# A change to a kernel

A Trainium2 kernel in raw Bass. Each change is traced through the code before it is run; then its result is given, and at the end why.

## The inputs

From the reference program:

~~~python
D_MODEL = 1024
BATCH = 1
SEQ = 512
DEPTH = 1
CHUNK = 64
NORM_EPS = 1e-6
N_HEADS_A = 4
HEAD_DIM_A = 128
KEY_DIM_A = N_HEADS_A * HEAD_DIM_A
VAL_DIM_A = N_HEADS_A * HEAD_DIM_A
CONV_WIDTH = 4
CONV_DIM = 2 * KEY_DIM_A + VAL_DIM_A
N_Q_HEADS_B = 8
N_KV_HEADS_B = 2
GQA_GROUP = N_Q_HEADS_B // N_KV_HEADS_B
HEAD_DIM_B = 64
Q_DIM_B = N_Q_HEADS_B * HEAD_DIM_B
KV_DIM_B = N_KV_HEADS_B * HEAD_DIM_B
WINDOW = 128
WINDOW_CHUNKS = WINDOW // CHUNK
IN_PROJ_WIDTHS = (CONV_DIM, VAL_DIM_A, N_HEADS_A, N_HEADS_A, Q_DIM_B, KV_DIM_B, KV_DIM_B, D_MODEL, D_MODEL)
IN_PROJ_DIM = sum(IN_PROJ_WIDTHS)
N_EXPERT_GROUPS = 4
EXPERTS_PER_GROUP = 4
N_EXPERTS = N_EXPERT_GROUPS * EXPERTS_PER_GROUP
TOP_K_IN_GROUP = 2
D_FF_EXPERT = 256
kernel_name = "hybrid_deltanet_swa_hmoe_block"
_drawn_inputs = setup_inputs
def setup_inputs(seed: int = 0) -> dict:
    key = jax.random.key(seed)
    ks = jax.random.split(key, 20)
    f32 = jnp.float32
    L = DEPTH
    def dense(k, shape, fan_in):
        return jax.random.normal(k, shape, f32) * fan_in ** -0.5
    def gain(k, shape):
        return 1.0 + 0.02 * jax.random.normal(k, shape, f32)
    dt = jnp.exp(jax.random.uniform(ks[5], (L, N_HEADS_A), f32, jnp.log(1e-3), jnp.log(1e-1)))
    return {
        "x": jax.random.normal(ks[0], (BATCH, SEQ, D_MODEL), f32),
        "norm_mix_w": gain(ks[1], (L, D_MODEL)),
        "w_in": dense(ks[2], (L, D_MODEL, IN_PROJ_DIM), D_MODEL),
        "conv_w": dense(ks[3], (L, CONV_WIDTH, CONV_DIM), CONV_WIDTH),
        "a_log": jnp.log(jax.random.uniform(ks[4], (L, N_HEADS_A), f32, 1.0, 16.0)),
        "dt_bias": dt + jnp.log(-jnp.expm1(-dt)),
        "delta_norm_w": gain(ks[6], (L, HEAD_DIM_A)),
        "sinks": 0.5 * jax.random.normal(ks[7], (L, N_Q_HEADS_B), f32),
        "w_out_a": dense(ks[8], (L, VAL_DIM_A, D_MODEL), VAL_DIM_A),
        "w_out_b": dense(ks[9], (L, Q_DIM_B, D_MODEL), Q_DIM_B),
        "w_out": dense(ks[10], (L, D_MODEL, D_MODEL), D_MODEL),
        "norm_ffn_w": gain(ks[11], (L, D_MODEL)),
        "w_router_group": dense(ks[12], (L, D_MODEL, N_EXPERT_GROUPS), D_MODEL),
        "b_router_group": 0.01 * jax.random.normal(ks[13], (L, N_EXPERT_GROUPS), f32),
        "w_router_expert": dense(ks[14], (L, D_MODEL, N_EXPERTS), D_MODEL),
        "b_router_expert": 0.01 * jax.random.normal(ks[15], (L, N_EXPERTS), f32),
        "w_gate": dense(ks[16], (L, N_EXPERTS, D_MODEL, D_FF_EXPERT), D_MODEL),
        "w_up": dense(ks[17], (L, N_EXPERTS, D_MODEL, D_FF_EXPERT), D_MODEL),
        "w_down": dense(ks[18], (L, N_EXPERTS, D_FF_EXPERT, D_MODEL), D_FF_EXPERT),
        "norm_final_w": gain(ks[19], (D_MODEL,)),
    }
def setup_inputs(seed=0):
    import zlib
    import numpy as np
    out = dict(_drawn_inputs(seed))
    spreads = {}
    factors = {'norm_mix_w': 2.678,
     'delta_norm_w': 12.297,
     'sinks': 64.0,
     'b_router_group': 54.081,
     'b_router_expert': 38.696,
     'norm_final_w': 8.067,
     'norm_ffn_w': 8.0}
    for name, (base, spread) in spreads.items():
        noise = np.random.default_rng([zlib.crc32(name.encode()), seed]).standard_normal(out[name].shape)
        drawn = base * np.exp(spread * noise) if base else spread * noise
        out[name] = __import__('jax').numpy.asarray(drawn.astype(out[name].dtype))
    for name, factor in factors.items():
        out[name] = (out[name] * factor).astype(out[name].dtype)
    return out
~~~

## The kernel

This version passes the check below. Parts that the changes do not touch are left out, as marked.

~~~python
from contextlib import ExitStack
import numpy as np
import concourse.bass as bass
from concourse import mybir
F32 = mybir.dt.float32
F32R = mybir.dt.float32r
ALU = mybir.AluOpType
ACT = mybir.ActivationFunctionType
AX = mybir.AxisListType
P = 128
D = 1024
S = 512
KT = D // P
TT = S // P
# ... lines 15 to 21 left out
GRP = HB // KVB
# ... lines 23 to 45 left out
BLOCK = 32
HALF = BLOCK // 2
# ... lines 48 to 51 left out
UNITS = NE + OVER
SEQ = [0, 1, 2, 3]
for _i in range(5):
# ... lines 55 to 60 stand in the diff
EMPTY = 8192.0
def build(nc, a, out):
    ctx = ExitStack()
    cursor = [16512]
    def at(name, shape, dt, offset):
        return nc.alloc_sbuf_tensor_at(name, shape, dt, offset=offset)
# ... lines 67 to 70 left out
    def new(name, shape, dt=F32):
        return at(name, shape, dt, region(int(np.prod(shape[1:])) * 4))
    with ctx:
        def sem(name):
            return ctx.enter_context(nc.semaphore(name))
# ... lines 76 to 79 left out
        r_h = region(4 * 2 * KT * S)
# ... lines 81 to 84 left out
        r_main = region(4 * 2 * KT * S)
# ... lines 86 to 88 left out
        r_b = region(4 * (6 * S))
# ... lines 90 to 92 left out
        r_tmp = region(4 * 3584)
# ... lines 94 to 96 left out
        r_o = region(4 * TT * D + 64)
        ob_hi = at("oB_hi", [P, 4, S], F32R, r_o)
        ob_lo = at("oB_lo", [P, 4, S], F32R, r_o + 4 * 4 * S)
        y = at("y_T", [P, TT, D], F32, r_x)
        xpad = [at(f"conv_in{i}", [P, S + 8], F32, r_o + i * 4 * (S + 8)) for i in range(2)]
        cacc = [at(f"conv_acc{i}", [P, S], F32, r_o + 4160 + i * 4 * S) for i in range(2)]
        v_f = cacc[0]
        front = [at(f"row_sums{i}", [P, HA, P], F32, o) for i, o in enumerate((r_o + 8256, r_o + 10304, r_tmp, r_tmp + 2048))]
# ... lines 105 to 111 stand in the diff
        ba_hi, ba_lo = ba_hl[:, :, 0:8], ba_hl[:, :, 8:16]
        ba_t = at("ba_T", [P, TT, 8], F32, r_tmp + 5376)
        ba_f = at("ba_F", [16, S], F32, r_tmp + 6144)
        ga1 = at("decay_in", [P, TT, HA], F32, r_tmp + 5504)
        ga2 = at("decay_abs", [P, TT, HA], F32, r_tmp + 5568)
# ... lines 117 to 129 left out
        sub_t = at("sub_product", [P, BLOCK, HALF], F32, r_g + 22528)
# ... lines 131 to 139 left out
        ffn_raw = 16512
        eraw = [at(f"ew_raw{i}", [P, UH], F32, (r_g if i < 6 else r_b) + 4096 * (i % 6)) for i in range(EXPERT_RING)]
        gu_at = (r_main, ffn_raw)
# ... lines 143 to 153 left out
        ot = [at(f"unit_out{i}", [P, D], F32, r_h + 8192 + 4096 * i) for i in range(2)]
        xs_hi = [at(f"unit_in_hi{i}", [P, KT, P], F32R, r_h + 16384 + 8192 * i) for i in range(2)]
        xs_lo = [at(f"unit_in_lo{i}", [P, KT, P], F32R, r_h + 20480 + 8192 * i) for i in range(2)]
        eg = at("gate_silu", [P, FF], F32, r_b + 8192)
        ea = [at(f"hidden_T{i}", [P, FF], F32, r_b + 9216 + 1024 * i) for i in range(2)]
        ea_hi = at("hidden_hi", [P, 2, P], F32R, r_tmp + 12288)
# ... lines 160 to 167 stand in the diff
            o = rt_at[0]
            rt_at[0] += (int(np.prod(shape[1:])) * 4 + 31) // 32 * 32
            return at(name, shape, dt, o)
        lg = rt("router_logits", [P, TT, NG + NE])
        gmx, gsm, gp = rt("group_max", [P, TT]), rt("group_sum", [P, TT]), rt("group_prob", [P, TT])
        gex, gkey, goh = rt("group_exp", [P, TT, NG]), rt("group_key", [P, TT, NG]), rt("group_onehot", [P, TT, NG])
        kmx = rt("key_max", [P, TT])
# ... lines 175 to 181 stand in the diff
        qs = rt("rank_shifted", [P, TT * NE])
        qm = rt("rank_of_chosen", [P, NE, TT], BF16)
        cnt, ovn, ends, obase = (rt(n_, [P, NE]) for n_ in ("tokens_of_expert", "extra_units", "extra_ends", "extra_base"))
        over = rt("count_over", [P, NE, 3])
        eprev = rt("extra_prefix", [P, NE, NE])
# ... lines 187 to 195 left out
        ident = new("ident", [P, P])
# ... lines 197 to 206 left out
        ssq = new("sum_squares", [P, TT])
# ... lines 208 to 227 left out
        before = new("earlier_tokens", [P, P])
        before_b = at("earlier_tokens_b", [P, P], BF16, region(2 * P))
        ones_b = at("ones_b", [P, P], BF16, region(2 * P))
        row_i = new("index_row_i", [P, P], I32)
# ... lines 232 to 238 left out
        ovid = [at(f"extra_token_codes{k}", [P, TT, 4], BF16, region(TT * 4 * 2)) for k in range(2)]
        wix = new("extra_weight_rows", [P, OVER, 4], I32)
# ... lines 241 to 246 stand in the diff
        x_in = [sem(f"x_in{t}") for t in range(TT)]
        small_in = sem("small_in")
# ... lines 249 to 282 left out
        ssq2, t_scaled, tt_ps, hf_act, hf_dve = sem("ssq2"), sem("ffn_scaled"), sem("ffn_F_ps"), sem("ffn_F_even"), sem("ffn_F_odd")
# ... lines 284 to 287 left out
        hot_done, ids_ps, ids_done = sem("rank_onehot_done"), sem("row_codes_ps"), sem("row_index_done")
        xg_in = [sem(f"unit_tokens_in{i}") for i in range(2)]
        ot_out = [sem(f"unit_rows_out{i}") for i in range(2)]
# ... lines 291 to 293 left out
        xt_ps, xs_hi_done, xs_lo_done = sem("unit_in_ps"), sem("unit_in_hi_done"), sem("unit_in_lo_done")
        gu_ps, gsilu, hid_done, hidt_ps = sem("gate_up_ps"), sem("gate_silu_done"), sem("hidden_done"), sem("hidden_F_ps")
        hid_hi, hid_lo, dn_ps, ot_done = sem("hidden_hi_done"), sem("hidden_lo_done"), sem("down_ps"), sem("unit_out_done")
        pair_in = [sem(f"expert_rows_in{t}") for t in range(TT)]
        tok_added = sem("y_added")
# ... lines 299 to 311 stand in the diff
            if u < 6:
                c0 = P * CONV_ORDER[2 * u]
# ... lines 314 to 340 left out
        def bc_mid(ap, n):
            return ap.unsqueeze(1).broadcast_to([ap.shape[0], n, ap.shape[1]])
        def bc_last(ap, n):
            return ap.unsqueeze(2).broadcast_to([ap.shape[0], ap.shape[1], n])
# ... lines 345 to 350 left out
        EARLY = 5
# ... lines 352 to 362 left out
        def out_count(n_, kh, t=TT - 1):
# ... lines 364 to 390 left out
        def down_banks(u):
            return (2, 3) if u == UNITS - 1 else (5, 6)
        def raw_sem(u, slot):
            return eraw_in[slot] if SEQ[u] < NE else extra_in[slot // 2]
        def place(kind, u, half=1):
# ... lines 396 to 402 left out
            return n % EXPERT_RING, (16 if SEQ[u] < NE else 32) * LOADS[n], n + 1
        def halves(gu, kind):
# ... lines 405 to 410 stand in the diff
        weight_rows = [w.rearrange("e (r k) f -> (e r) (k f)", k=KT // 2) for w in (a["w_gate"][0], a["w_up"][0])]
        weight_rows.append(a["w_down"][0].rearrange("e r d -> (e r) d"))
        kv_ = lambda r: r[:, :].rearrange("p (k n) -> p k n", k=KT)
        low_hbm = nc.dram_tensor("chunk_low_hbm", (P // BLOCK * TT * HA, BLOCK * BLOCK), F32)
# ... lines 415 to 426 left out
        def _(sp):
            for t in range(TT):
                sp.dma_start(x[:, t, :], a["x"][0, t * P:(t + 1) * P, :]).then_inc(x_in[t], 16)
            for u in range(UNITS_PRE):
# ... lines 431 to 433 left out
                for dst, src in unit_sources(u):
                    if u == 0:
# ... lines 436 to 441 stand in the diff
                        bs = slice(BLOCK * b, BLOCK * (b + 1))
                        sp.dma_start(low_hbm[TT * HA * b:TT * HA * (b + 1), :].rearrange("c (i j) -> i c j", i=BLOCK),
# ... lines 444 to 462 left out
                if u == 1:
# ... lines 464 to 470 left out
                    for t in range(TT):
                        sp.dma_start(inv_hbm[:, HA * t:HA * (t + 1), :],
                                     sub_t[:, :, :].rearrange("p i c -> p (i c)").rearrange("p (h c) -> p h c", h=HA)).then_inc(scratch_out, 16)
            sp.wait_ge(mul_done, 16)
            sp.dma_start(y[:, :, :], a["x"][0].rearrange("(t p) d -> p t d", p=P)).then_inc(x2_in, 16)
            sp.dma_start(nfin[:, :], a["norm_final_w"].rearrange("(o d) -> o d", o=1).to_broadcast([P, D])).then_inc(x2_in, 16)
            sp.dma_start(nffn[:, :], a["norm_ffn_w"].to_broadcast([P, D])).then_inc(x2_in, 16)
            def load(kind, u):
                if SEQ[u] >= NE:
                    return
                for half in range(2):
                    slot, _, count = place(kind, u, half)
# ... lines 483 to 490 left out
            for t in range(TT):
                if t < TT - 1:
                    sp.wait_ge(t_scaled, t + 1)
                else:
                    sp.wait_ge(choice_exp, ROW_SCALED)
                sp.dma_start(h_rows[t * P:(t + 1) * P, :], tx[t][:, :]).then_inc(rows_out, 16)
            for u in range(1, UNITS - 1):
                load(KIND_G, u + 1)
                load(KIND_D, u - 1)
# ... lines 500 to 511 stand in the diff
            sp.wait_ge(stored, 16 * TT)
        @block.gpsimd
        def _(pool):
            n = [0]
            def link(ins):
# ... lines 517 to 522 stand in the diff
            nc.gpsimd.memset(ones[:, :], 1.0)
            link(nc.gpsimd.memset(tri[:, :], 1.0))
# ... lines 525 to 528 left out
            nc.gpsimd.tensor_scalar(negm[:, :], tri[:, :], -1.0, -NEG, ALU.add, ALU.mult).then_inc(pool_set, 1)
# ... lines 530 to 552 left out
            nc.gpsimd.iota(row_i[:, :], pattern=[[1, P]], base=-255, channel_multiplier=0).then_inc(pool_set, 1)
            nc.gpsimd.memset(sub_t[:, :, :], 0.0).then_inc(pool_set, 1)
            link(nc.gpsimd.memset(sub_x[:, :, :], 0.0))
            for half in range(2):
                x_ = sub_x[64 * half:64 * half + 64, :, :]
# ... lines 558 to 563 stand in the diff
                link(nc.gpsimd.tensor_tensor(sub_t[:, j + 1:, :], sub_l[:, j + 1:, j:j + 1].broadcast_to(w),
                                             sub_x[:, j:j + 1, :].broadcast_to(w), ALU.mult))
                ins = nc.gpsimd.tensor_tensor(sub_x[:, j + 1:, :], sub_x[:, j + 1:, :], sub_t[:, j + 1:, :], ALU.subtract)
# ... lines 567 to 570 left out
            def fetch(u):
                c = SEQ[u]
                pool.wait_ge(ids_done, 1 + batch_of(c))
                if u >= 2:
                    pool.wait_ge(xt_ps, u - 1)
                nc.gpsimd.indirect_dma_start(
                    out=xg[u % 2][:, :], out_offset=None, in_=h_rows[:, :],
                    in_offset=bass.IndirectOffsetOnAxis(ap=ridx[:, c, 1:2], axis=0),
                    bounds_check=S - 1, oob_is_err=False).then_inc(xg_in[u % 2], 16)
            def load_extra(kind, u):
# ... lines 581 to 583 left out
                pool.wait_ge(choice_step, EXPERTS_KNOWN)
                for half in range(2):
                    slot, _, count = place(kind, u, half)
                    pool.wait_ge(elo_done, count - EXPERT_RING)
                    c = 2 * (kind == KIND_D) + half
                    nc.gpsimd.indirect_dma_start(
                        out=eraw[slot][:, :], out_offset=None, in_=weight_rows[kind],
                        in_offset=bass.IndirectOffsetOnAxis(ap=wix[:, x_, c:c + 1], axis=0),
# ... lines 592 to 599 stand in the diff
                    bounds_check=2 * S - 1, oob_is_err=False).then_inc(ot_out[u % 2], 16)
            pool.wait_ge(rows_out, 16 * TT)
            for u in range(4):
                fetch(u)
            for u in range(UNITS):
                load_extra(KIND_G, u + 4)
# ... lines 606 to 613 stand in the diff
            def link(ins):
                n[0] += 1
                ins.then_inc(act_step, 1)
                act.wait_ge(act_step, n[0])
            def split_hi(u):
# ... lines 619 to 621 left out
                act.activation(whi[u % RING][:, :], raw[u % RING][:, :], ACT.Copy).then_inc(hi_done, 1)
# ... lines 623 to 628 left out
            for t in range(TT):
                act.wait_ge(x_in[t], 16)
                link(act.activation(junk[:, :], x[:, t, :], ACT.Square, accum_out=ssq[:, t:t + 1]))
                act.activation(rst[:, t:t + 1], ssq[:, t:t + 1], ACT.Sqrt, scale=1.0 / D, bias=epsb[:, :]).then_inc(ssq_done, 1)
            act.wait_ge(first_in, 16)
            act.activation(kv_(whi[0])[:, 0:KT // 2, 0:P], kv_(raw[0])[:, 0:KT // 2, 0:P], ACT.Copy).then_inc(first_hi, 1)
            act.wait_ge(cols_done, 1)
            for k in range(KT):
                if k == KT // 2:
                    act.wait_ge(raw_in[0], raw_value(0))
                    act.activation(kv_(whi[0])[:, KT // 2:, 0:P], kv_(raw[0])[:, KT // 2:, 0:P], ACT.Copy).then_inc(hi_done, 1)
                act.wait_ge(ht_ps, k + 1)
                act.activation(h_hi[:, k, :], ps[k][:, :], ACT.Copy, scale=cols[:, k:k + 1]).then_inc(ht_hi, 1)
            act.activation(kv_(whi[0])[:, :, P:], kv_(raw[0])[:, :, P:], ACT.Copy).then_inc(hi_done, 1)
            act.wait_ge(small_in, 96)
            act.activation(ba_hi[:, :, :], ba_raw[:, :, :], ACT.Copy).then_inc(ba_hi_done, 1)
# ... lines 645 to 648 left out
            def square_sums(q):
                for t in range(TT):
# ... lines 651 to 653 left out
                    for h in range(HA):
                        ins = act.activation(sq_kq[:, h, :], bank4(turn_bank(t, q))[:, h, :], ACT.Square,
                                             accum_out=(ssq_q if q else ssk)[:, t, h:h + 1])
                    ins.then_inc(kqs_done, 1)
            def decay_exps(t):
                act.wait_ge(dec_in, t + 1)
                act.activation(dec_l[t % 2][:, :, :], dec_l[t % 2][:, :, :], ACT.Exp, scale=-1.0).then_inc(dec_done, 1)
                act.activation(kq[:, t, :, :], kq[:, t, :, :], ACT.Exp).then_inc(dec_done, 1)
                act.activation(front[t][:, :, :], bank4(2 + t % 2), ACT.Exp).then_inc(dec_done, 1)
            for i in range(ITEMS):
                act.wait_ge(proj_ps, i + 1)
                if i < CONV_ITEMS:
# ... lines 666 to 668 left out
                    act.activation(xpad[i % 2][:, 3:3 + S], ps[i % 2][:, :], ACT.Copy).then_inc(proj_evac, 1)
                elif i < 16:
                    act.activation(qb[:, i - 12, :], ps[i % 2][:, :], ACT.Copy).then_inc(proj_evac, 1)
                elif i == 16:
                    act.activation(kb[:, :], ps[i % 2][:, :], ACT.Copy).then_inc(proj_evac, 1)
# ... lines 674 to 704 left out
            def probs_exp(a_):
                c0, b = CHUNK if a_ >= 2 else P, a_ % 2
                act.wait_ge(max_done, a_ + 1)
                for h in range(GRP):
                    act.activation(pb[b][:, h, c0:], pb[b][:, h, c0:], ACT.Exp, bias=nmx[b][:, h:h + 1],
                                   accum_out=sms[b][:, h:h + 1])
# ... lines 711 to 792 left out
            def split_expert(kind, u):
                if kind == KIND_D:
                    if u == UNITS - 1:
                        act.wait_ge(gu_ps, u)
                    elif u:
                        act.wait_ge(dn_ps, u)
                    dst = [down_home(u)[0][:, h, :] for h in range(2)]
                else:
                    if u >= 2:
                        act.wait_ge(gu_ps, u - 1)
                    dst = halves(gu_hi[u % 2], kind)
                for half in range(2):
                    slot, arrived, _ = place(kind, u, half)
                    act.wait_ge(raw_sem(u, slot), arrived)
                    act.activation(dst[half], eraw[slot][:, :], ACT.Copy).then_inc(ehi_done, 1)
            for t in range(TT):
# ... lines 809 to 812 left out
                act.wait_ge(tt_ps, t + 1)
                act.activation(hf[0][:, :, t * P:(t + 1) * P], bank4(4 + t % 3), ACT.Copy).then_inc(hf_act, 1)
            def last_features(half):
                for k in range(4):
                    ins = act.activation(last_f[:, 4 * half + k, :], hf[half][:, k, S - P:], ACT.Copy,
                                         scale=cols[:, 57 + 4 * half + k:58 + 4 * half + k])
# ... lines 819 to 822 left out
            for t in range(TT):
                act.wait_ge(y_done, 4 + t + 1)
                if t:
                    act.wait_ge(ssq2, t)
                act.activation(junk_m[:, :], y[:, t, :], ACT.Square, accum_out=ssq[:, t:t + 1]).then_inc(ssq2, 1)
                act.wait_ge(ssq2, t + 1)
                act.activation(rst[:, t:t + 1], ssq[:, t:t + 1], ACT.Sqrt, scale=1.0 / D, bias=epsb[:, :]).then_inc(rms_root, 1)
# ... lines 830 to 832 left out
            act.wait_ge(tt_ps, 2 * TT + 1)
            for h in range(2):
                ins = act.activation(tx[TT - 1][:, S * h:S * (h + 1)], ps[2 + h][:, :], ACT.Copy, scale=rst[:, TT - 1:TT])
            ins.then_inc(choice_exp, 1)
            act.wait_ge(choice_step, GD_IN)
            act.activation(gex[:, :, :], gex[:, :, :], ACT.Exp).then_inc(choice_exp, 1)
            act.wait_ge(choice_step, ED_IN)
            act.activation(dif[:, :], dif[:, :], ACT.Exp).then_inc(choice_exp, 1)
            split_expert(KIND_G, 1)
            split_expert(KIND_U, 1)
            def split_in_hi(u):
                act.wait_ge(xt_ps, u + 1)
                if u >= 2:
                    act.wait_ge(gu_ps, u - 1)
                for h in range(2):
                    act.activation(xs_hi[u % 2][:, 4 * h:4 * h + 4, :], bank4(turn_bank_of(u, h)), ACT.Copy).then_inc(xs_hi_done, 1)
            def unit_out(u):
# ... lines 850 to 858 stand in the diff
                    act.wait_ge(gu_ps, u)
                    if u >= 2:
# ... lines 861 to 863 left out
                    split_expert(KIND_G, u + 1)
                if 2 <= u < UNITS:
# ... lines 866 to 871 stand in the diff
                    act.wait_ge(hidt_ps, u)
                    act.activation(ea_hi[:, :, :], hid_bank(u - 1), ACT.Copy).then_inc(hid_hi, 1)
                if u == UNITS - 1:
# ... lines 875 to 888 stand in the diff
        def _(dve):
            n = [0]
            def link(ins):
                n[0] += 1
                ins.then_inc(dve_step, 1)
                dve.wait_ge(dve_step, n[0])
            def split_lo(u):
                s = u % RING
                dve.wait_ge(hi_done, split_count(u))
                dve.tensor_tensor(wlo[s][:, :], raw[s][:, :], whi[s][:, :].bitcast(F32), ALU.subtract).then_inc(lo_done, 1)
# ... lines 899 to 909 left out
            dve.tensor_tensor(kv_(wlo[0])[:, 0:KT // 2, 0:P], kv_(raw[0])[:, 0:KT // 2, 0:P],
                              kv_(whi[0])[:, 0:KT // 2, 0:P].bitcast(F32), ALU.subtract).then_inc(half_done, 1)
            dve.wait_ge(cols_done, 1)
            for k in range(KT):
                if k == KT // 2:
                    dve.wait_ge(hi_done, 1)
                    dve.tensor_tensor(kv_(wlo[0])[:, KT // 2:, 0:P], kv_(raw[0])[:, KT // 2:, 0:P],
                                      kv_(whi[0])[:, KT // 2:, 0:P].bitcast(F32), ALU.subtract).then_inc(lo_done, 1)
                dve.wait_ge(ht_hi, k + 1)
                dve.scalar_tensor_tensor(h_lo[:, k, :], ps[k][:, :], cols[:, k:k + 1],
                                         h_hi[:, k, :].bitcast(F32), ALU.mult, ALU.subtract).then_inc(ht_lo, 1)
            dve.wait_ge(hi_done, split_count(0))
            dve.tensor_tensor(kv_(wlo[0])[:, :, P:], kv_(raw[0])[:, :, P:], kv_(whi[0])[:, :, P:].bitcast(F32),
                              ALU.subtract).then_inc(lo_done, 1)
# ... lines 924 to 926 left out
            dve.tensor_tensor(ba_lo[:, :, :], ba_raw[:, :, :], ba_hi[:, :, :].bitcast(F32), ALU.subtract).then_inc(ba_lo_done, 1)
# ... lines 928 to 1042 left out
            def score_max(a_):
# ... lines 1044 to 1048 left out
                for b in range(2):
                    bank = ps[b][:, :].rearrange("p (h c) -> p h c", h=2)
                    hs = GRP * g + 2 * b
# ... lines 1052 to 1172 left out
            def split_expert_lo(kind, u):
                for half in range(2):
                    slot, _, count = place(kind, u, half)
# ... lines 1176 to 1242 left out
            dve.tensor_tensor(gex[:, :, :], gl, bc_last(gmx[:, :], NG), ALU.subtract).then_inc(choice_step, 1)
# ... lines 1244 to 1251 left out
            dve.tensor_tensor(dif[:, :], m2[:, :], m1[:, :], ALU.subtract).then_inc(choice_step, 1)
            one_hot(e2[:, :, :], ig[:, :, :], m2[:, :], ekey[:, :, :])
            link(dve.tensor_tensor(e12[:, :, :], e1[:, :, :], e2[:, :, :], ALU.add))
            dve.tensor_tensor(selb[:, :, :, :], over_experts(goh[:, :, :]), over_groups(e12[:, :, :]), ALU.mult).then_inc(choice_step, 1)
# ... lines 1256 to 1267 left out
            def one_hots(b):
# ... lines 1269 to 1276 left out
                dve.tensor_tensor(hot[b % 2][:, :, 0:w], row_rep[:, :, 0:w], bc_mid(col, P), ALU.is_equal).then_inc(hot_done, 1)
            def row_ids(b):
# ... lines 1279 to 1282 left out
                dve.tensor_tensor(ridx[:, u0:u0 + n_u, :], idf[:, 0:n_u, :], codes[:, :, 2:3].broadcast_to([P, n_u, 2]),
                                  ALU.add).then_inc(ids_done, 1)
                dve.wait_ge(ids_done, b + 1)
# ... lines 1286 to 1293 left out
            row_ids(3)
            dve.wait_ge(choice_exp, GD_OUT)
# ... lines 1296 to 1305 stand in the diff
                for h in range(2):
                    dve.wait_ge(xs_hi_done, 2 * u + h + 1)
                    ins = dve.tensor_tensor(xs_lo[u % 2][:, 4 * h:4 * h + 4, :], bank4(turn_bank_of(u, h)),
                                            xs_hi[u % 2][:, 4 * h:4 * h + 4, :].bitcast(F32), ALU.subtract)
                ins.then_inc(xs_lo_done, 1)
            def extra_units():
# ... lines 1312 to 1318 left out
                dve.scalar_tensor_tensor(wix[:, :, :], bc_last(pex[:, :], 4), 2.0 * P, bc_mid(wbase[:, :], OVER),
                                         ALU.mult, ALU.add).then_inc(choice_step, 1)
# ... lines 1321 to 1324 left out
                link(dve.scalar_tensor_tensor(fpos[:, :, :], r3, float(P), hpos[:, :, :], ALU.is_ge, ALU.mult))
                link(dve.tensor_tensor(dprod[:, :, :], sel12[:, :, :, :, :].rearrange("p k t g e -> p k (t g e)"),
                                       bc_mid(fpos[:, :, :].rearrange("p t e -> p (t e)"), 2), ALU.mult))
                link(dve.tensor_reduce(dpos[:, :], dprod[:, :, :].rearrange("p k (t e) -> p (k t) e", t=TT), AX.X, ALU.add))
# ... lines 1329 to 1334 stand in the diff
            for u in range(UNITS + 1):
                if u:
# ... lines 1337 to 1346 left out
                if u:
# ... lines 1348 to 1350 left out
                    dve.tensor_tensor(ea_lo[:, :, :], hid_bank(u - 1), ea_hi[:, :, :].bitcast(F32),
                                      ALU.subtract).then_inc(hid_lo, 1)
# ... lines 1353 to 1355 left out
                    split_expert_lo(KIND_U, u + 1)
                if 1 <= u <= 4:
# ... lines 1358 to 1383 stand in the diff
                pe.matmul(out_ap, lhs_hi, rhs_hi, start=first, stop=False)
                pe.matmul(out_ap, lhs_hi, rhs_lo, start=False, stop=False)
# ... lines 1386 to 1389 left out
            for t in range(2):
# ... lines 1391 to 1393 left out
                if t == 0:
                    pe.wait_ge(rows_in, 64)
                    pe.transpose(ps[7][:, 0:65], rows[:, :], ident[0:65, 0:65]).then_inc(rows_ps, 1)
# ... lines 1397 to 1431 left out
            for i in range(ITEMS):
# ... lines 1433 to 1437 left out
                else:
                    pe.wait_ge(half_done, FIRST_ROWS_LO)
# ... lines 1440 to 1756 left out
            def unit_in(u):
                pe.wait_ge(xg_in[u % 2], 16 * (u // 2 + 1))
                if u == 1:
                    pe.wait_ge(ids_done, 4)
# ... lines 1761 to 1765 left out
                ins.then_inc(xt_ps, 1)
            def gate_up(u, ks):
# ... lines 1768 to 1771 left out
                if ks[-1] == KT - 1:
                    ins.then_inc(gu_ps, 1)
# ... lines 1774 to 1778 left out
            def down(u):
# ... lines 1780 to 1786 left out
                for n_ in range(2):
                    ns = slice(S * n_, S * (n_ + 1))
                    for f in range(2):
                        ins = three(ps[down_banks(u)[n_]][:, :], ea_hi[:, f, :], ea_lo[:, f, :], w_hi[:, f, ns], w_lo[:, f, ns],
                                    f == 0, f == 1)
                ins.then_inc(dn_ps, 1)
            unit_in(0)
# ... lines 1794 to 1799 stand in the diff
                pe.wait_ge(xs_lo_done, u + 1)
                if u >= 2:
# ... lines 1802 to 1805 left out
                gate_up(u, range(KT // 2, KT))
                if u:
# ... lines 1808 to 1813 stand in the diff
def kernel(**inputs):
    import concourse.bacc as bacc
# ... lines 1816 to 1826 left out
~~~

## The check

Each version is built for the chip and then run in the instruction-level simulator with its race detector on. The run must end, and the outputs must be finite and agree with the reference within bounds. A version can fail by a data race, a semaphore race, a deadlock, NaN or inf, wrong values, a read of memory that it has not written, or a refusal by the build. The simulator fills memory that was never written with NaN and refuses most reads of bytes that still belong to an earlier tile. The race detector takes semaphore waits and drains, with what follows from them, as order. Queue order serves between TensorE's matmuls and transposes, except in the row-tile case below; on another engine it does not order a compute instruction's write after an earlier compute instruction's read, whatever the distance. It also counts as data races, when nothing orders them, two engines on one PSUM bank and 32-partition quadrant, reads included; two matmuls from different row tiles of one tiling mode into one bank and quadrant; and two Pool instructions in which different Q7 cores both read or both write the same 16 partitions, the cores being counted from each operand's start partition. A wait on an engine's compute instruction covers its earlier compute instructions. Most reads of SBUF or PSUM bytes last written under another tensor's name are refused, padding included.

## Change 1, to the kernel above

~~~diff
--- before.py
+++ after.py
@@ -55,6 +55,8 @@
     SEQ += [NE + _i, 4 + 2 * _i, 5 + 2 * _i]
 SEQ += [NE + 5, 14, NE + 6, 15]
 EXPERT_RING = 8
+LATE = (UNITS - 2, UNITS - 1)
+DIAG = TT - 1
 UH = U // 2
 BF16 = mybir.dt.bfloat16
 I32 = mybir.dt.int32
@@ -105,7 +107,6 @@
         dec_l = [at(f"decay_to_earlier{i}", [P, HA, P], F32, r_o + 12352 + 2048 * i) for i in range(2)]
         sq_kq = at("square_kq_T", [P, HA, P], F32, r_tmp + 12288)
         junk = at("square_junk", [P, D], F32, r_tmp)
-        junk_f = at("square_junk_final", [P, D], F32, r_main)
         rows = at("small_rows", [65, P], F32, r_tmp + 4096)
         ba_raw = at("ba_raw", [P, KT, 8], F32, r_tmp + 4608)
         ba_hl = at("ba_hi_lo", [P, KT, 16], F32R, r_tmp + 4864)
@@ -160,8 +161,16 @@
         ea_lo = at("hidden_lo", [P, 2, P], F32R, r_tmp + 13312)
         nfin = at("norm_final_b", [P, D], F32, r_tmp + 4096)
         nffn = at("norm_ffn_b", [P, D], F32, r_tmp + 8192)
-        pair = [at(f"expert_rows{k}", [P, TT, D], F32, r_main + 16384 * k) for k in range(2)]
-        out_t = at("out_T", [P, TT, D], F32, ffn_raw)
+        out_t = at("out_T", [P, TT, D], F32, r_main)
+        junk_f = at("square_junk_final", [P, D], F32, r_main + 16384)
+        l_hi = [at(f"late_out_hi{i}", [P, D], F32R, o) for i, o in enumerate((r_h + 12288, r_h + 8192))]
+        l_lo = [at(f"late_out_lo{i}", [P, D], F32R, o) for i, o in enumerate((r_h + 4096, r_h))]
+        l_oh = [at(f"late_onehot{i}", [P, TT, P], F32R, r_tmp + 2048 * i) for i in range(2)]
+        row_f = at("index_row_f", [P, P], F32, r_b + 11264)
+        free_gu = gu_at[UNITS % 2] + 8192
+        pair_at = ((r_tmp + 8192, r_o), (r_o + 4096, r_h + 24576), (free_gu, free_gu + 4096), (free_gu + 16384, free_gu + 20480))
+        pair = [[at(f"expert_rows{t}_{k}", [P, D], F32, o) for k, o in enumerate(ks)] for t, ks in enumerate(pair_at)]
+        diag = at("second_weight_diagonal", [P, DIAG, P], F32, r_o + 8192)
         hot = [at(f"rank_onehot{i}", [P, P, 16], BF16, r_o + 4096 * i) for i in range(2)]
         rt_at = [r_o + 8192]
         def rt(name, shape, dt=F32):
@@ -175,7 +184,7 @@
         eprod = rt("group_logits", [P, TT, NG, EG])
         ig, ekey = rt("in_group", [P, TT, EG]), rt("expert_key", [P, TT, EG])
         e1, e2, e12 = rt("first_onehot", [P, TT, EG]), rt("second_onehot", [P, TT, EG]), rt("both_onehot", [P, TT, EG])
-        m1, m2, dif, w1, w2 = (rt(n_, [P, TT]) for n_ in ("first_logit", "second_logit", "logit_gap", "first_weight", "second_weight"))
+        m1, m2, dif = (rt(n_, [P, TT]) for n_ in ("first_logit", "second_logit", "logit_gap"))
         sel = rt("chosen", [P, TT, NG, EG])
         selb = rt("chosen_b", [P, TT, NG, EG], BF16)
         sel12 = rt("chosen_by_choice", [P, 2, TT, NG, EG])
@@ -241,6 +250,9 @@
         wbase = new("weight_row_of_partition", [P, 4])
         ridx = new("row_index", [P, UNITS + 1, 2], I32)
         brg = new("router_bias", [P, NG + NE])
+        w12 = new("slot_weights", [P, 2, TT])
+        w12_f = new("slot_weights_F", [2 * TT, P])
+        l_row, l_col, l_w = new("late_rows", [P, 2]), new("late_rows_by_tile", [P, 2, TT]), new("late_weights", [P, 2])
         row_rep = at("index_row_repeated", [P, P, 16], BF16, tri_at)
         assert cursor[0] <= 229368, cursor[0]
         ps = [ctx.enter_context(nc.psum_tensor(f"bank{i}", [P, S], F32)) for i in range(8)]
@@ -299,13 +311,17 @@
         pool_set = sem("gpsimd_set")
         IDENT_SET, CONSTS, DIST_SET, ROUTE_CONSTS, ZERO_SET, SUB_DONE = range(1, 7)
         choice_step = sem("choice_step")
-        GD_IN, ED_IN, SEL_DONE, EXPERTS_KNOWN = range(1, 5)
+        GD_IN, ED_IN, SEL_DONE, WEIGHTS_SET, EXPERTS_KNOWN, LATE_SET = range(1, 7)
         choice_exp = sem("choice_exp")
-        ROW_SCALED, GD_OUT, ED_OUT = range(1, 4)
+        ROW_SCALED, GD_OUT, ED_OUT, WEIGHTS_COPIED = range(1, 5)
+        WEIGHTS_TURNED = 2 * TT + 2
         fin_done, stored = sem("final_done"), sem("stored")
+        slots_out, wt_in = sem("slot_rows_zeroed_then_weights_out"), sem("late_weights_in")
+        ROWS_ZEROED, WEIGHTS_OUT = 16 * 16, 16 * 17
+        late_hi, late_lo = sem("late_out_hi_done"), sem("late_out_lo_done")
         first_in, first_hi = sem("w_first_rows_in"), sem("w_first_rows_hi")
         half_done = sem("dve_half_done")
-        FIRST_ROWS_LO, LAST_OUT = 1, 2
+        FIRST_ROWS_LO = 1
         w_in = a["w_in"][0].rearrange("(k p) n -> p k n", p=P)
         def unit_sources(u):
             r = raw[u % RING][:, :].rearrange("p (k n) -> p k n", k=KT)
@@ -405,6 +421,8 @@
             return [gu[:, kind, KT // 2 * h:KT // 2 * (h + 1), :].rearrange("p k f -> p (k f)") for h in range(2)]
         h_rows = nc.dram_tensor("ffn_rows", (S, D), F32)
         o_rows = nc.dram_tensor("expert_rows_hbm", (2 * S, D), F32)
+        wt_rows = nc.dram_tensor("slot_weights_hbm", (2 * S, 1), F32)
+        late_bank = ((7, 1), (0, 4), (5, 6), (2, 3))
         w_gate_v = a["w_gate"][0].rearrange("e (p k) f -> e p (k f)", p=P)
         w_up_v = a["w_up"][0].rearrange("e (p k) f -> e p (k f)", p=P)
         w_down_v = a["w_down"][0].rearrange("e (f p) d -> e p f d", p=P)
@@ -436,6 +454,11 @@
                         sp.dma_start(dst[:, 0:KT // 2, :], src[:, 0:KT // 2, :]).then_inc(first_in, 16)
                         dst, src = dst[:, KT // 2:, :], src[:, KT // 2:, :]
                     sp.dma_start(dst, src).then_inc(raw_in[u % RING], 16)
+                if 4 <= u < 8:
+                    for r_ in range(2 * (u - 4), 2 * (u - 4) + 2):
+                        for half in range(2):
+                            sp.dma_start(o_rows[P * r_:P * (r_ + 1), S * half:S * (half + 1)],
+                                         sub_t[:, :, :].rearrange("p i c -> p (i c)")).then_inc(slots_out, 16)
                 if u == U_SIDE - 1:
                     sp.wait_ge(low_done, TT)
                     for b in range(P // BLOCK):
@@ -500,12 +523,12 @@
                 load(KIND_U, u + 1)
             load(KIND_D, UNITS - 2)
             load(KIND_D, UNITS - 1)
-            sp.wait_ge(ot_out[(UNITS - 2) % 2], 16 * ((UNITS - 2) // 2 + 1))
-            sp.wait_ge(ot_out[(UNITS - 1) % 2], 16 * ((UNITS - 1) // 2 + 1))
-            sp.wait_ge(gu_ps, UNITS)
+            for u in (LATE[0] - 2, LATE[0] - 1):
+                sp.wait_ge(ot_out[u % 2], 16 * (u // 2 + 1))
+            sp.wait_ge(gu_ps, UNITS - 1)
             for t in range(TT):
                 for k in range(2):
-                    sp.dma_start(pair[k][:, t, :], o_rows[S * k + t * P:S * k + (t + 1) * P, :]).then_inc(pair_in[t], 16)
+                    sp.dma_start(pair[t][k][:, :], o_rows[S * k + t * P:S * k + (t + 1) * P, :]).then_inc(pair_in[t], 16)
             for t in range(TT):
                 sp.wait_ge(fin_done, t + 1)
                 sp.dma_start(out[0, t * P:(t + 1) * P, :], out_t[:, t, :]).then_inc(stored, 16)
@@ -517,6 +540,7 @@
                 n[0] += 1
                 ins.then_inc(pool_step, 1)
                 pool.wait_ge(pool_step, n[0])
+            nc.gpsimd.memset(l_w[:, :], 0.0)
             link(nc.gpsimd.memset(ident[:, :], 0.0))
             nc.gpsimd.affine_select(out=ident[:, :], in_=ident[:, :], compare_op=ALU.not_equal, fill=1.0,
                                     base=0, pattern=[[-1, P]], channel_multiplier=1).then_inc(pool_set, 1)
@@ -558,6 +582,7 @@
                 link(nc.gpsimd.affine_select(out=x_, in_=x_, compare_op=ALU.not_equal, fill=1.0, base=-HALF * half,
                                              pattern=[[1, BLOCK], [-1, HALF]], channel_multiplier=0))
             pool.wait_ge(scratch_out, 16 * (TT + P // BLOCK))
+            pool.wait_ge(slots_out, ROWS_ZEROED)
             pool.wait_ge(low_in, 32)
             for j in range(BLOCK - 1):
                 w = [P, BLOCK - 1 - j, HALF]
@@ -592,8 +617,6 @@
                         bounds_check=2 * P * NE - 1, oob_is_err=False).then_inc(extra_in[slot // 2], 16)
             def spread(u):
                 pool.wait_ge(ot_done, u + 1)
-                if u == UNITS - 1:
-                    pool.wait_ge(half_done, LAST_OUT)
                 nc.gpsimd.indirect_dma_start(
                     out=o_rows[:, :], out_offset=bass.IndirectOffsetOnAxis(ap=ridx[:, SEQ[u], 0:1], axis=0),
                     in_=ot[u % 2][:, :], in_offset=None,
@@ -606,8 +629,17 @@
                 if u + 4 < UNITS:
                     fetch(u + 4)
                 load_extra(KIND_D, u + 2)
-                spread(u)
+                if u < LATE[0]:
+                    spread(u)
                 load_extra(KIND_U, u + 4)
+                if u == 13:
+                    pool.wait_ge(slots_out, WEIGHTS_OUT)
+                    pool.wait_ge(ids_done, EARLY + 4)
+                    for i, v in enumerate(LATE):
+                        nc.gpsimd.indirect_dma_start(
+                            out=l_w[:, i:i + 1], out_offset=None, in_=wt_rows[:, :],
+                            in_offset=bass.IndirectOffsetOnAxis(ap=ridx[:, SEQ[v], 0:1], axis=0),
+                            bounds_check=2 * S - 1, oob_is_err=False).then_inc(wt_in, 16)
         @block.scalar
         def _(act):
             n = [0]
@@ -850,9 +882,17 @@
                 act.wait_ge(dn_ps, u + 1)
                 if u >= 2:
                     act.wait_ge(ot_out[u % 2], 16 * (u // 2))
-                for h in range(1 if u == UNITS - 1 else 2):
-                    ins = act.activation(ot[u % 2][:, S * h:S * (h + 1)], ps[down_banks(u)[h]][:, :], ACT.Copy)
+                for h in range(2):
+                    ins = act.activation(ot[u % 2][:, S * h:S * (h + 1)], ps[5 + h][:, :], ACT.Copy)
                 ins.then_inc(ot_done, 1)
+            def late_out_hi(i):
+                u = LATE[i]
+                act.wait_ge(dn_ps, u + 1)
+                act.wait_ge(wt_in, 32)
+                act.wait_ge(ot_out[u % 2], 16 * (u // 2))
+                for h in range(2):
+                    act.activation(l_hi[i][:, S * h:S * (h + 1)], ps[down_banks(u)[h]][:, :], ACT.Copy,
+                                   scale=l_w[:, i:i + 1]).then_inc(late_hi, 1)
             split_in_hi(0)
             for u in range(UNITS + 1):
                 if u:
@@ -866,6 +906,11 @@
                     unit_out(u - 2)
                 if u + 1 < UNITS:
                     split_in_hi(u + 1)
+                if u == 0:
+                    act.wait_ge(tt_ps, WEIGHTS_TURNED)
+                    act.activation(w12_f[:, :], ps[1][0:2 * TT, 0:P], ACT.Copy).then_inc(choice_exp, 1)
+                    act.wait_ge(choice_exp, WEIGHTS_COPIED)
+                    act.dma_start(wt_rows[:, :].rearrange("(r p) o -> r (p o)", p=P), w12_f[:, :]).then_inc(slots_out, 16)
                 if u:
                     if u < UNITS:
                         split_expert(KIND_D, u - 1)
@@ -875,14 +920,14 @@
                     split_expert(KIND_D, u)
                 if 0 < u < UNITS - 1:
                     split_expert(KIND_U, u + 1)
-            unit_out(UNITS - 2)
-            unit_out(UNITS - 1)
+            late_out_hi(0)
+            late_out_hi(1)
             act.activation(warm[:, :], epsb[:, :], ACT.Sqrt)
             for t in range(TT):
                 act.wait_ge(tok_added, t + 1)
                 if t:
                     act.wait_ge(ssq2, TT + t)
-                act.activation(junk[:, :], y[:, t, :], ACT.Square, accum_out=ssq[:, t:t + 1]).then_inc(ssq2, 1)
+                act.activation(junk_f[:, :], y[:, t, :], ACT.Square, accum_out=ssq[:, t:t + 1]).then_inc(ssq2, 1)
                 act.wait_ge(ssq2, TT + t + 1)
                 act.activation(rst[:, t:t + 1], ssq[:, t:t + 1], ACT.Sqrt, scale=1.0 / D, bias=epsb[:, :]).then_inc(rms_root, 1)
         @block.vector
@@ -1296,10 +1341,10 @@
             link(dve.tensor_reduce(gsm[:, :], gex[:, :, :], AX.X, ALU.add))
             link(dve.reciprocal(gp[:, :], gsm[:, :]))
             dve.wait_ge(choice_exp, ED_OUT)
-            link(dve.tensor_scalar(w1[:, :], dif[:, :], 1.0, None, ALU.add))
-            link(dve.reciprocal(w1[:, :], w1[:, :]))
-            link(dve.tensor_tensor(w1[:, :], w1[:, :], gp[:, :], ALU.mult))
-            link(dve.tensor_tensor(w2[:, :], w1[:, :], dif[:, :], ALU.mult))
+            link(dve.tensor_scalar(w12[:, 0, :], dif[:, :], 1.0, None, ALU.add))
+            link(dve.reciprocal(w12[:, 0, :], w12[:, 0, :]))
+            link(dve.tensor_tensor(w12[:, 0, :], w12[:, 0, :], gp[:, :], ALU.mult))
+            dve.tensor_tensor(w12[:, 1, :], w12[:, 0, :], dif[:, :], ALU.mult).then_inc(choice_step, 1)
             row_ids(4)
             split_expert_lo(KIND_G, 1)
             def split_in_lo(u):
@@ -1329,6 +1374,16 @@
                 link(dve.tensor_tensor(zf[:, :, :], bc_mid(dpos[:, :], OVER), bc_last(slot_c[:, :], 2 * TT), ALU.subtract))
                 link(dve.tensor_scalar(zq[:, 0:OVER, :], zf[:, :, :], -256.0, -56.0, ALU.max, ALU.min))
                 one_hots(EARLY)
+            def late_tokens():
+                dve.tensor_copy(row_f[:, :], row_i[:, :])
+                for i, u in enumerate(LATE):
+                    ins = dve.tensor_copy(l_row[:, i:i + 1], ridx[:, SEQ[u], 1:2])
+                link(ins)
+                for t in range(TT):
+                    ins = dve.tensor_scalar(l_col[:, :, t], l_row[:, :], -float(P * t + 255), None, ALU.add)
+                link(ins)
+            def late_onehot(i):
+                dve.tensor_tensor(l_oh[i][:, :, :], bc_mid(row_f[:, :], TT), bc_last(l_col[:, i, :], P), ALU.is_equal)
             split_in_lo(0)
             split_expert_lo(KIND_U, 1)
             dve.memset(zq[:, OVER:, :], 0.0)
@@ -1358,26 +1413,51 @@
                     row_ids(EARLY + u - 1)
                     if u < 4:
                         one_hots(EARLY + u)
-            def add_experts(t):
+                if u == 6:
+                    late_tokens()
+                if u in (7, 8):
+                    late_onehot(u - 7)
+                if u == 9:
+                    dve.wait_ge(choice_step, WEIGHTS_SET)
+                    for t in range(DIAG):
+                        ins = dve.tensor_scalar(diag[:, t, :], ident[:, :], w12[:, 1, t:t + 1], None, ALU.mult)
+                    ins.then_inc(choice_step, 1)
+            def late_out_lo(i):
+                dve.wait_ge(xt_ps, LATE[i] + 1)
+                for h in range(2):
+                    hs = slice(S * h, S * (h + 1))
+                    dve.wait_ge(late_hi, 2 * i + h + 1)
+                    dve.scalar_tensor_tensor(l_lo[i][:, hs], ps[down_banks(LATE[i])[h]][:, :], l_w[:, i:i + 1],
+                                             l_hi[i][:, hs].bitcast(F32), ALU.mult, ALU.subtract).then_inc(late_lo, 1)
+            def add_pair(t, k):
                 dve.wait_ge(pair_in[t], 32)
-                link(dve.scalar_tensor_tensor(y[:, t, :], pair[0][:, t, :], w1[:, t:t + 1], y[:, t, :], ALU.mult, ALU.add))
-                dve.scalar_tensor_tensor(y[:, t, :], pair[1][:, t, :], w2[:, t:t + 1], y[:, t, :],
-                                         ALU.mult, ALU.add).then_inc(tok_added, 1)
-            def unit_out_half(u):
-                dve.wait_ge(dn_ps, u + 1)
-                dve.wait_ge(ot_out[u % 2], 16 * (u // 2))
-                dve.tensor_copy(ot[u % 2][:, S:], ps[down_banks(u)[1]][:, :]).then_inc(half_done, 1)
-            unit_out_half(UNITS - 1)
+                link(dve.scalar_tensor_tensor(y[:, t, :], pair[t][k][:, :], w12[:, k, t:t + 1], y[:, t, :], ALU.mult, ALU.add))
+            def add_late(t):
+                dve.wait_ge(dn_ps, UNITS + t + 1)
+                for n_ in range(2):
+                    ns = slice(S * n_, S * (n_ + 1))
+                    ins = dve.tensor_tensor(y[:, t, ns], y[:, t, ns], ps[late_bank[t][n_]][:, :], ALU.add)
+                ins.then_inc(tok_added, 1)
             def final_norm(t):
                 dve.wait_ge(rms_root, TT + t + 1)
                 link(dve.reciprocal(rst[:, t:t + 1], rst[:, t:t + 1]))
                 dve.scalar_tensor_tensor(out_t[:, t, :], y[:, t, :], rst[:, t:t + 1], nfin[:, :],
                                          ALU.mult, ALU.mult).then_inc(fin_done, 1)
-            add_experts(0)
-            for t in range(1, TT):
-                add_experts(t)
-                final_norm(t - 1)
-            final_norm(TT - 1)
+            late_out_lo(0)
+            add_pair(0, 0)
+            add_pair(1, 0)
+            late_out_lo(1)
+            add_pair(2, 0)
+            add_late(0)
+            add_pair(3, 0)
+            final_norm(0)
+            add_late(1)
+            add_pair(3, 1)
+            add_late(2)
+            final_norm(1)
+            add_late(3)
+            final_norm(2)
+            final_norm(3)
         @block.tensor
         def _(pe):
             def three(out_ap, lhs_hi, lhs_lo, rhs_hi, rhs_lo, first, last):
@@ -1794,6 +1874,11 @@
             for u in range(UNITS):
                 if u + 1 < UNITS:
                     unit_in(u + 1)
+                if u == 0:
+                    pe.wait_ge(choice_step, WEIGHTS_SET)
+                    pe.transpose(ps[1][0:2 * TT, 0:P], w12[:, :, :].rearrange("p k t -> p (k t)"), ident[:, :]).then_inc(tt_ps, 1)
+                if u == 1:
+                    pe.wait_ge(choice_exp, WEIGHTS_COPIED)
                 if 1 <= u <= 4:
                     row_codes(EARLY + u - 1)
                 pe.wait_ge(elo_done, place(KIND_U, u)[2])
@@ -1808,6 +1893,25 @@
                     down(u - 1)
             hidden_f(UNITS - 1)
             down(UNITS - 1)
+            def late_rows(t, i):
+                pe.wait_ge(late_lo, 2 * i + 2)
+                for n_ in range(2):
+                    ns = slice(S * n_, S * (n_ + 1))
+                    o = ps[late_bank[t][n_]][:, :]
+                    pe.matmul(o, l_oh[i][:, t, :], l_hi[i][:, ns], start=t >= DIAG and i == 0, stop=False)
+                    ins = pe.matmul(o, l_oh[i][:, t, :], l_lo[i][:, ns], start=False, stop=i == 1)
+                return ins
+            pe.wait_ge(choice_step, LATE_SET)
+            for t in range(TT):
+                if t < DIAG:
+                    pe.wait_ge(pair_in[t], 32)
+                    if t == 2:
+                        pe.wait_ge(late_lo, 2)
+                    for n_ in range(2):
+                        pe.matmul(ps[late_bank[t][n_]][:, :], diag[:, t, :], pair[t][1][:, S * n_:S * (n_ + 1)],
+                                  start=True, stop=False)
+                late_rows(t, 0)
+                late_rows(t, 1).then_inc(dn_ps, 1)
 _INS = ["x", "norm_mix_w", "w_in", "conv_w", "a_log", "dt_bias", "delta_norm_w", "sinks", "w_out_a", "w_out_b",
         "w_out", "norm_ffn_w", "w_router_group", "b_router_group", "w_router_expert", "b_router_expert",
         "w_gate", "w_up", "w_down", "norm_final_w"]
~~~

### Trace

1. Hunks in order.
- Constants: `LATE` and `DIAG`.
- Tiles: `junk_f` moves to r_main+16384 and `out_t` to r_main. New are `l_hi/l_lo` in r_h, `l_oh` in r_tmp, `row_f` in r_b, eight separate `pair` tiles, and `diag` at r_o+8192.
- `w1,w2` become `w12`; `w12_f`, `l_row`, `l_col`, `l_w` are added.
- Semaphores: `choice_step` has 6 values, `choice_exp` 4, `tt_ps` one more; `slots_out`, `wt_in`, `late_hi`, `late_lo` are new.
- DRAM: `wt_rows`. Banks: `late_bank`.
- SP: zeroes `o_rows` from `sub_t`; the pair loads start earlier.
- Pool: memset of `l_w`, a wait on the zeroing, no spread for late units, weight gathers at u=13.
- ACT: copies turned weights out, stores them, and scales late outputs.
- DVE: late one-hots, diagonal, low parts, new final order.
- PE: transpose into bank 1, then diagonal and one-hot matmuls.

2. Unit numbering. SEQ holds 4+15+4 = 23 entries, so UNITS=23 and LATE=(21,22), with SEQ values 22 and 15. Spreads run for u=0..20. `late_out_hi(0)` wants `ot_out[1]` at 160: odd units 1..19 give ten. `late_out_hi(1)` wants `ot_out[0]` at 176: even units 0..20 give eleven. SP waits for the same 160 and 176. All counts are reachable, and they cover every remaining scatter.

3. Is `ot_done` still waited for at 22 or 23? It now ends at 21, since ACT at u=22 calls `unit_out(20)` and the two later calls are gone. Pool's `spread` needs at most 21. The waits in `down`, lines 1780 to 1786, are left out. Down(21) reuses banks 5,6 and would need 21, which arrives. Down(22) uses banks 2,3 and needs no evacuation of unit 21. No printed line asks for more.

4. `choice_step`: gex input 1, dif 2, selb 3, `w12[:,1]` 4, wix 5, diag 6. Pool's `EXPERTS_KNOWN` is now 5 and matches wix, which is issued after w12. `choice_exp`: row scaled 1, gex 2, dif 3, w12_f 4. The printed waits on `tt_ps` reached 9 before, and the new transpose makes 10; the omitted PE lines hold the earlier increments.

5. Cycle at u=0? PE waits for choice_step 4, which DVE reaches before its unit loop and which needs choice_exp 3, issued by ACT before its loop. ACT then waits for the transpose after `split_in_hi(1)`, whose `unit_in(1)` precedes the transpose on PE. There is no cycle.

6. Bank 1 at u=0. The transpose writes ps[1] partitions 0 to 7, and DVE may still be in `row_ids(4)`, because choice_step 4 precedes it. A conflict needs batch 4's codes in bank 1. The bank choice of `row_codes` is left out. The new wait on `WEIGHTS_COPIED` at u=1 guards `gate_up(1)`. Nothing printed puts batch 4 in that bank, so this stays a residual risk.

7. Zeroing `o_rows`. u=4..7, two row blocks and two halves make 16 DMAs, 256 in all. `sub_t` has 32*16 = 512 elements per partition, matching a [128,512] destination, and 8 row blocks cover 1024 rows. The source must already be zero: the same SP stream has a loop reading `sub_t` near its `if u == 1:` block, whose wait lies in omitted lines. Pool overwrites `sub_t` only after `pool.wait_ge(slots_out, ROWS_ZEROED)`, which also orders later scatters behind the zeroing. ACT's 17th increment comes long after that wait, so 256 can only be the zero DMAs. The full count means the data has landed.

8. Weights. The transpose gives row r=4k+t and column p, stored at 128r+p = 512k+128t+p, the slot number used by `ridx[...,0]`. Pool waits for 272 and `ids_done` 9 (5 early batches plus 4). Out-of-bounds slots keep the 0.0 from `memset(l_w)`, which the next linked memset's wait covers. ACT waits for wt_in 32; DVE follows through `late_hi`.

9. One-hot. `row_i` is j-255 and `l_col` is row-(128t+255), so equality holds at j=row-128t. The copies are followed by `link(ins)`, whose wait covers the earlier ones; `l_col` is linked as well. `late_onehot` has no increment, but PE first waits for `late_lo` 2, a later DVE instruction. `ridx` is complete by u=4 and read at u=6. As stationary operand, [slot, token] sends each slot to its token; an empty slot carries weight 0.

10. Memory.
- `row_f` takes r_b+11264..11776, after `ea[1]` ends at 11264 and below 12288.
- `l_oh` takes r_tmp 0..4096, and the final square now uses `junk_f`, not `junk`; `nfin` begins at 4096.
- `pair[0][0]` replaces `nffn`, used before the units.
- `pair[0][1]` and `pair[1][0]` replace `hot`, last used by u=4.
- `pair[1][1]` lies on `xs_hi[1]`, last read by gate_up(21), and SP waits for gu_ps 22.
- `free_gu` is ffn_raw+8192, so tiles take 8192..16384 and 24576..32768 of buffer 1, also last read by unit 21's gate and up. `split_expert(KIND_D, 22)` waits for gu_ps 22, so down(22) weights seem to live in that buffer too. The offsets of `down_home` are omitted, and only the gate parts 0..8192 and 16384..24576 are left by the pair layout.
- `l_hi[0]` is `ot[1]` and `l_hi[1]` is `ot[0]`, matching unit parity. `l_lo` is guarded by `xt_ps`, which fits `xg` there.
- `diag` covers 1536 bytes of routing tiles (`router_logits` through most of `chosen`), read before u=9 behind linked waits.
- `new` adds well under 1 KiB; the total cannot be formed.

11. Final PSUM traffic. ACT reads bank 5 and then 6; DVE waits for `late_hi` per half, so the two never share a bank; the same holds for 2,3. PE t=0 writes 7,1 and t=1 writes 0,4 after down(22), whose inputs required the ACT and DVE reads of unit inputs and hidden banks. t=2 into 5,6 waits for late_lo 2. For t=3 into 2,3, `late_rows(3,0)` names only 2, but `late_rows(0,1)` already waited for 4. Each bank gets one start=True first and a stop last. DVE's `add_late(t)` waits for dn_ps 24+t, matching 23 downs plus one per tile.

12. Sums and order. First-choice rows come from four `add_pair(t,0)`. Second-choice rows come from `diag` for t=0..2 and `add_pair(3,1)` for t=3. Late units come through PE. Late slots in `o_rows` are zero, so nothing is doubled. `y` updates are linked before `add_late`, and `final_norm` waits for `rms_root` after `tok_added`. `out_t` and `junk_f` overwrite buffer 0 only after dn_ps 24, past gate_up(22).

13. Operands. Hi and lo matmuls pair F32R with F32R, and `diag` with `pair` is F32 on both sides, 512 columns in one bank. `scalar_tensor_tensor` has one PSUM tensor. All are legal.

14. No fault is found in the printed lines. The riskiest new accesses are the PE write to bank 1 at u=0 and the early pair loads beside down(22). The latter rests on `sp.wait_ge(gu_ps, UNITS - 1)` and the 8192-byte offset. The forecast is a pass; the main alternative is a data race on one of these two.

Verdict before the run: it passes the check (chance of passing: 75 in 100).

### Result

The version passed the check. It also gave the right result on a Trainium2 chip.

## Why change 1 passed

A near version produced NaN or inf:

~~~text
NonfiniteError: expert_rows_hbm has 3072 nan elements, 2.34375%
~~~

From that version to this one:

~~~diff
--- before.py
+++ after.py
@@ -317,5 +317,6 @@
         WEIGHTS_TURNED = 2 * TT + 2
         fin_done, stored = sem("final_done"), sem("stored")
-        wt_out, wt_in = sem("slot_weights_out"), sem("late_weights_in")
+        slots_out, wt_in = sem("slot_rows_zeroed_then_weights_out"), sem("late_weights_in")
+        ROWS_ZEROED, WEIGHTS_OUT = 16 * 16, 16 * 17
         late_hi, late_lo = sem("late_out_hi_done"), sem("late_out_lo_done")
         first_in, first_hi = sem("w_first_rows_in"), sem("w_first_rows_hi")
@@ -454,4 +455,9 @@
                         dst, src = dst[:, KT // 2:, :], src[:, KT // 2:, :]
                     sp.dma_start(dst, src).then_inc(raw_in[u % RING], 16)
+                if 4 <= u < 8:
+                    for r_ in range(2 * (u - 4), 2 * (u - 4) + 2):
+                        for half in range(2):
+                            sp.dma_start(o_rows[P * r_:P * (r_ + 1), S * half:S * (half + 1)],
+                                         sub_t[:, :, :].rearrange("p i c -> p (i c)")).then_inc(slots_out, 16)
                 if u == U_SIDE - 1:
                     sp.wait_ge(low_done, TT)
@@ -577,4 +583,5 @@
                                              pattern=[[1, BLOCK], [-1, HALF]], channel_multiplier=0))
             pool.wait_ge(scratch_out, 16 * (TT + P // BLOCK))
+            pool.wait_ge(slots_out, ROWS_ZEROED)
             pool.wait_ge(low_in, 32)
             for j in range(BLOCK - 1):
@@ -627,5 +634,5 @@
                 load_extra(KIND_U, u + 4)
                 if u == 13:
-                    pool.wait_ge(wt_out, 16)
+                    pool.wait_ge(slots_out, WEIGHTS_OUT)
                     pool.wait_ge(ids_done, EARLY + 4)
                     for i, v in enumerate(LATE):
@@ -904,5 +911,5 @@
                     act.activation(w12_f[:, :], ps[1][0:2 * TT, 0:P], ACT.Copy).then_inc(choice_exp, 1)
                     act.wait_ge(choice_exp, WEIGHTS_COPIED)
-                    act.dma_start(wt_rows[:, :].rearrange("(r p) o -> r (p o)", p=P), w12_f[:, :]).then_inc(wt_out, 16)
+                    act.dma_start(wt_rows[:, :].rearrange("(r p) o -> r (p o)", p=P), w12_f[:, :]).then_inc(slots_out, 16)
                 if u:
                     if u < UNITS:
~~~

The change stops scattering the last two units (`if u < LATE[0]: spread(u)`), yet SP still loads every row: `sp.dma_start(pair[t][k][:, :], o_rows[...])`. Rows belonging to units 21 and 22 then have no writer. Their values reach `y` through `add_pair` or through `diag`, and a non-zero weight would carry whatever they hold.

The protecting lines are the sixteen DMAs of `sub_t` into `o_rows` under `if 4 <= u < 8:`. They write 8 row blocks by 2 halves, so all 1024 rows, 512 columns at a time. `pool.wait_ge(slots_out, ROWS_ZEROED)` waits for all 256 counts before Pool overwrites `sub_t`, and so before any scatter. The zero rows make the ordinary path add nothing, while `late_rows` adds the late products.

The near version lacks those DMAs and that wait. Its message fits exactly: 3072 elements are 3 rows of 1024, and 2.34375% is 3072 of 131072, one 128-row load. Likely the load met late units' slots in its block; the message names the tensor but not the DMA. The NaN fill for unwritten memory is the checker's rule. On a chip such rows would hold unknown old data (not run). In the kernel before the change, every unit was scattered, so each slot had a writer.

The trace in hindsight. The forecast was right. Step 7 with step 12 decided it: 16 DMAs, 256 counts, all 1024 rows zeroed, "Late slots in `o_rows` are zero, so nothing is doubled". The trace did not say that without the zeroing those rows would be unwritten and read as NaN, which is what the near run shows.

The unit, semaphore and byte counts recompute as written.

Step 3 (waits in `down`), step 6 (bank of batch 4's codes), step 7 (the wait that makes `sub_t` zero before SP reads it) and step 10 (`down_home`) rested on left-out lines. The pass settles these doubts for the checker. The right result on the chip agrees, but names none of them singly.

To carry over. When a change stops some units from writing a DRAM buffer that is still loaded whole, check that every skipped row has another writer, and that its source is still intact and its completion count is waited for before the later writes.
